# A change to a kernel

A Trainium2 kernel in Tile. Each change is traced through the code before it is run; then its result is given, and at the end why.

## The inputs

From the reference program:

~~~python
D_MODEL = 1024
BATCH = 1
SEQ = 256
DEPTH = 2
GRID_W = 64
CTX_LEN = 256
HEAD_DIM = 64
Q_BLOCK = 128
D_FF = 2816
N_MOD = 9
ROPE_BASE = 10000.0
EPS = 1e-6
NEG = -1e30
A_HEADS = 8
A_KV_HEADS = 2
A_WINDOW = 128
B_HEADS = 4
B_V_DIM = 2 * HEAD_DIM
C_HEADS = 8
C_Q_RANK = 768
C_KV_RANK = 256
C_NOPE = 64
C_ROPE = 32
C_V = 64
D_HEADS = 8
D_WIN_ROWS = 8
D_WIN_COLS = 16
N_EVEN = (DEPTH + 1) // 2
N_ODD = DEPTH // 2
AB_SPLITS = (A_HEADS * HEAD_DIM, B_HEADS * 2 * HEAD_DIM, A_KV_HEADS * HEAD_DIM, A_KV_HEADS * HEAD_DIM, B_HEADS * 2 * HEAD_DIM, B_HEADS * B_V_DIM)
AB_Q_WIDTH = AB_SPLITS[0] + AB_SPLITS[1]
AB_IN = sum(AB_SPLITS)
AB_OUT = A_HEADS * HEAD_DIM + B_HEADS * B_V_DIM
CD_SPLITS = (C_Q_RANK, D_HEADS * HEAD_DIM, C_KV_RANK + C_ROPE, D_HEADS * HEAD_DIM, D_HEADS * HEAD_DIM)
CD_Q_WIDTH = CD_SPLITS[0] + CD_SPLITS[1]
CD_IN = sum(CD_SPLITS)
CD_OUT = C_HEADS * C_V + D_HEADS * HEAD_DIM
NORM_EPS = 1e-6
D_FF_2 = 2752
A_HEADS_2 = 6
A_WIDTH = 384
def setup_inputs(seed=0):
    out = dict(first_inputs(seed))
    for name, value in second_inputs(seed + 1).items():
        if name != "x":
            out[name + "_2"] = value
    return out
def setup_inputs(seed=0):
    import zlib
    import numpy as np
    out = dict(_drawn_inputs(seed))
    spreads = {}
    factors = {'a_q_norm': 8.0,
     'a_k_norm': 8.0,
     'a_sink': 8.0,
     'b_q_norm': 4.565,
     'b_k_norm': 4.424,
     'b_lambda_q1': 6.615,
     'b_lambda_k1': 8.0,
     'b_lambda_q2': 5.075,
     'b_lambda_k2': 7.941,
     'c_q_a_norm': 8.0,
     'c_kv_a_norm': 5.801,
     'c_q_nope_norm': 8.0,
     'c_q_rope_norm': 8.0,
     'c_k_nope_norm': 8.0,
     'c_k_rope_norm': 8.0,
     'd_q_norm': 8.0,
     'd_k_norm': 8.0,
     'd_rpb': 3.79,
     'ffn1_norm_2': 2.958,
     'rwkv_k_k_2': 7.21,
     'rwkv_k_a_2': 4.365,
     'rwkv_ln_w_2': 5.464,
     'rwkv_ln_b_2': 8.0,
     'rwkv_vres_mu_2': 11.185,
     'rwkv_v0_2': 16.687,
     'dsa_kv_norm_2': 6.484,
     'ffn2_norm_2': 4.386,
     'final_norm_2': 7.886}
    for name, (base, spread) in spreads.items():
        noise = np.random.default_rng([zlib.crc32(name.encode()), seed]).standard_normal(out[name].shape)
        drawn = base * np.exp(spread * noise) if base else spread * noise
        out[name] = jnp.asarray(drawn.astype(out[name].dtype))
    for name, factor in factors.items():
        out[name] = (out[name] * factor).astype(out[name].dtype)
    return out
~~~

## The kernel

This version passes the check below. Parts that the changes do not touch are left out, as marked.

~~~python
import math
from contextlib import ExitStack
import numpy as np
import concourse.bass as bass
import concourse.tile as tile
from concourse import mybir
from concourse._compat import with_exitstack
from concourse.masks import make_identity
F32 = mybir.dt.float32
F32R = mybir.dt.float32r
I32 = mybir.dt.int32
AF = mybir.ActivationFunctionType
# ... lines 13 to 15 left out
P = 128
D = 1024
KT = D // P
S = 256
T2 = 2 * S
NF = 22
NH = NF // 2
CH = 2048
# ... lines 24 to 38 left out
TAKEN = -3.3e38
N_SLOT = 18
LANES = {"gi": 8, "gx": 4}
N_RKV = 9
BANKS = {"mm": 3, "pj": 2, "pr": 1, "ax": 2}
TURN = ("mm", "pj", "mm", "pr", "mm", "pj")
def offsets(spec):
    o, n = {}, 0
    for name, w in spec:
        o[name] = (n, n + w)
        n += w
    return o, n
ROW, ROW_N = {}, []
for spec in (ROW_SPEC[:9], ROW_SPEC[9:]):
    o, n = offsets(spec)
    ROW.update(o)
    ROW_N.append(n)
COL, COL_N = offsets(COL_SPEC)
CON, CON_N = offsets(CON_SPEC)
LAM0 = 0.8 - 0.6 * math.exp(-0.3 * 0)
class Net:
    def __init__(s, ctx, tc, a):
        s.tc, s.nc, s.a, s.ctx = tc, tc.nc, a, ctx
        nc = s.nc
        s.cst = ctx.enter_context(tc.tile_pool(name="cst", bufs=1))
        s.ps = ctx.enter_context(tc.tile_pool(name="ps", bufs=1, space=PSUM))
        s.ident = s.cst.tile([P, P], F32, name="ident")
        make_identity(nc, s.ident)
        s.ones = s.cst.tile([P, P], F32, name="ones")
        nc.vector.memset(s.ones, 1.0)
        s.side = []
        s.turn = 0
        s.sqa, s.rs, s.rcs = [None, None], [None, None], [None, None]
        s.epst = s.cst.tile([P, 1], F32, name="epst")
        nc.vector.memset(s.epst, EPS)
        s.epsg = s.cst.tile([P, 1], F32, name="epsg")
        nc.vector.memset(s.epsg, 64e-5)
        s.colt = s.cst.tile([P, COL_N], F32, name="colt")
        nc.sync.dma_start(s.colt, a["colc"])
        s.colh = s.cst.tile([P, COL_N], F32, name="colh")
# ... lines 79 to 85 stand in the diff
        s.nrm = ctx.enter_context(s.tc.tile_pool(name=name + "nrm", bufs=1))
        s.small = ctx.enter_context(s.tc.tile_pool(name=name + "small", bufs=4))
        s.hp = ctx.enter_context(s.tc.tile_pool(name=name, bufs=1))
    def bank(s, tag, n):
        return s.ps.tile([P, 512], F32, name=tag, tag=tag, bufs=BANKS[tag])[:, :n]
    def mm(s, n=512):
        s.turn = (s.turn + 1) % len(TURN)
        return s.bank(TURN[s.turn], n)
    def ax(s, n=512):
        return s.bank("ax", n)
    def raw(s, src, n):
        t = s.wraw.tile([P, CH], F32, name="wr", tag="wr")
        s.nc.sync.dma_start(t[:, :n], src)
        return t
    def chunk(s, src, n=CH, unit=P):
        t = s.raw(src, n)
        size = -(-n // unit // 4) * unit
        parts = []
        for a in range(0, n, size):
            m = min(size, n - a)
            h = s.wspl.tile([P, CH // 4], F32R, name="wh", tag="wh")
            l = s.wspl.tile([P, CH // 4], F32R, name="wl", tag="wl")
            s.split(h[:, :m], l[:, :m], t[:, a:a + m])
            parts.append((h, l))
        def w(a, m=P):
            i, a = a // size, a % size
            return tuple(v[:, a:a + m] for v in parts[i])
        return w
    def split(s, h, l, x):
        s.nc.scalar.activation(h, x, AF.Copy)
        s.nc.vector.tensor_tensor(l, x, h.bitcast(F32), OP.subtract)
    def mm3(s, out, l, r, start, stop):
        nc = s.nc
        (lh, ll), (rh, rl) = l, r
        nc.tensor.matmul(out, lh, rh, start=start, stop=False)
        nc.tensor.matmul(out, lh, rl, start=False, stop=False)
        nc.tensor.matmul(out, ll, rh, start=False, stop=stop)
    def sq_add(s, dt, u):
        nc = s.nc
        x = s.x[u][:, dt]
        if dt == 0:
            s.sqa[u] = (s.hp if u else s.cst).tile([P, S], F32, name=f"sqa{u}", tag=f"sqa{u}", bufs=1)
            nc.scalar.activation(s.sqa[u], x, AF.Square)
        else:
            t = s.nrm.tile([P, S], F32, name="sqt", tag="h1", bufs=3)
# ... lines 131 to 139 stand in the diff
        p = s.bank(tag, 2 * m) if tag else s.ax(2 * m)
        rhs = s.ones[:, 0:2] if heads == 1 else s.m_bones[:, 0:P:64]
        for t in range(m):
            nc.tensor.matmul(p[:, 2 * t:2 * t + 2], acc[:, t * P:(t + 1) * P], rhs, start=True, stop=True)
        r = s.small.tile([P, 8], F32, name="rc", tag=f"rc{tag}")[:, :2 * m] if out is None else out
        if floor is None:
            nc.scalar.activation(r, p, AF.Sqrt, bias=s.epst if eps == EPS else s.epsg, scale=1.0 / n)
        else:
            nc.scalar.activation(r, p, AF.Sqrt)
            nc.vector.tensor_scalar(r, r, floor, None, op0=OP.max)
        nc.vector.reciprocal(r, r)
        return r
    def rstd(s, acc, n, heads=1, tag=None, **kw):
        return s.spread(s.token_rstd(acc, n, heads, tag=tag, **kw), acc.shape[-1], heads, tag)
    def spread(s, r, T, heads=1, tag=None):
        nc = s.nc
        q = s.bank(tag, T) if tag else s.ax(T)
        w = P // heads
        for t in range(T // P):
            for h in range(heads):
                nc.tensor.matmul(q[h * w:(h + 1) * w, t * P:(t + 1) * P],
                                 r[:, 2 * t + h:2 * t + h + 1].to_broadcast([P, w]), s.ident,
                                 start=True, stop=True, tile_position=(0, h * w))
        return q
    def mod_setup(s):
        nc = s.nc
        s.cv = s.hp.tile([P, KT, 2], F32, name="cv")
        nc.sync.dma_start(s.cv, s.a["cT"])
        nc.scalar.activation(s.cv, s.cv, AF.Silu)
        s.bmod = s.hp.tile([P, 2, 72], F32, name="bmod")
        nc.sync.dma_start(s.bmod, s.a["bmodT"])
        s.mod = [s.hp.tile([P, 72, 2], F32, name=f"mod{l}") for l in range(2)]
    def mods(s, l, i):
        nc = s.nc
        pick = s.mp.tile([P, 2, 32], F32, name="pick", tag="pick")
        nc.gpsimd.memset(pick, 0.0)
        for u in range(2):
            nc.gpsimd.memset(pick[:, u, u:u + 1], 1.0)
        acc = [s.mp.tile([P, D], F32, name=f"macc{u}", tag=f"macc{u}") for u in range(2)]
        for k0 in range(0, KT, 2):
            w = s.mp.tile([P, CH], F32, name="wm", tag="wm", bufs=2).rearrange("p (k c) -> p k c", k=2)
            nc.sync.dma_start(w, s.a["w_mod"][l, k0 * P:(k0 + 2) * P, i * D:(i + 1) * D]
                              .rearrange("(k p) c -> p k c", p=P))
            for k in range(2):
                for u in range(2):
                    c = s.cv[:, k0 + k, u:u + 1]
                    for h in (slice(0, D // 2), slice(D // 2, D)):
                        if k0 + k == 0:
                            nc.scalar.activation(acc[u][:, h], w[:, k, h], AF.Copy, scale=c)
                        else:
                            nc.vector.scalar_tensor_tensor(acc[u][:, h], w[:, k, h], c, acc[u][:, h],
                                                           op0=OP.mult, op1=OP.add)
            if k0 + 2 < KT:
                yield
        p = s.ax(S)
        for u in range(2):
            for j in range(4):
                nc.tensor.matmul(p[32 * j:32 * j + 32], pick[:, u], acc[u][:, j * S:(j + 1) * S],
                                 start=(u == 0), stop=(u == 1), tile_position=(0, 32 * j))
        m = s.nrm.tile([P, 512], F32, name="mrow", tag="t1", bufs=2)[:, :S]
        nc.scalar.activation(m, p, AF.Copy)
        q = s.ax(S)
        for b in range(2):
            nc.tensor.transpose(q[:, b * P:(b + 1) * P], m[:, b * P:(b + 1) * P], s.ident)
        q = q.rearrange("p (b j m) -> p j b m", b=2, j=4)[:, :, :, 0:2]
        v = s.mod[l][:, 8 * i:8 * i + 8, :]
        b = s.bmod[:, l, 8 * i:8 * i + 8].rearrange("p (j b) -> p j b", b=2)
        nc.vector.tensor_tensor(v.rearrange("p (j b) m -> p j b m", b=2), q,
                                b[:, :, :, None].to_broadcast([P, 4, 2, 2]), OP.add)
        if i % 3 == 1:
            nc.vector.tensor_scalar(v, v, 1.0, None, op0=OP.add)
        if i in (2, 8):
            nc.vector.tensor_scalar(v, v, 0.5, None, op0=OP.mult)
        yield
    def tick(s):
        while s.side:
            try:
                next(s.side[0])
                return
            except StopIteration:
                s.side.pop(0)
    def drain(s):
        while s.side:
            s.tick()
    def mcol(s, l, i, dt, u):
# ... lines 225 to 231 stand in the diff
    def h_block(s, l, i, dt, u):
        nc = s.nc
        c = slice(u * S, (u + 1) * S)
        t = s.nrm.tile([P, S], F32, name="ht", tag="h1", bufs=3)
        sh, hh = s.mcol(l, i, dt, u), s.hh[:, dt, c]
        nc.vector.scalar_tensor_tensor(t, s.x[u][:, dt], s.mcol(l, i + 1, dt, u), s.rs[u], op0=OP.mult, op1=OP.mult)
        nc.scalar.activation(hh, t, AF.Identity, bias=sh)
        nc.vector.scalar_tensor_tensor(s.hl[:, dt, c], t, sh, hh.bitcast(F32), op0=OP.add, op1=OP.subtract)
    def start(s):
        nc = s.nc
        c32 = s.mp.tile([P, KT, 32], F32, name="c32")
        nc.gpsimd.memset(c32, 0.0)
        nc.gpsimd.tensor_copy(c32[:, :, 0:2], s.cv)
        gus = [(s.mm(), s.mm()), (s.mm(), s.mm()), (s.mm(), s.mm())]
        todo = []
        nc.sync.dma_start(s.x[0], s.a["xT"][0])
        with s.tc.tile_pool(name="st", bufs=1) as sp:
            for i in range(0, KT, 2):
                p = s.ax(P)
                for v in range(2):
                    w = sp.tile([P, KT, 2 * P], F32, name="ws", tag="ws", bufs=4)
                    c = v * D + i * P
                    nc.sync.dma_start(w, s.a["w_mod"][0, :, c:c + 2 * P].rearrange("(k p) c -> p k c", p=P))
                    for k in range(KT):
                        for j in range(2):
                            q = 64 * v + 32 * j
                            nc.tensor.matmul(p[q:q + 32], c32[:, k], w[:, k, j * P:(j + 1) * P],
                                             start=(k == 0), stop=(k == KT - 1), tile_position=(0, q))
                wr = sp.tile([P, 3, 2, 2 * P], F32, name="wg", tag="wg", bufs=3)
                for j in range(3):
                    nc.sync.dma_start(wr[:, j], s.a["f_gu"][0, j].rearrange("p (m c) -> p m c", m=2)[:, :, i * P:(i + 2) * P])
                m = s.nrm.tile([P, 512], F32, name="mrow", tag="t1", bufs=2)[:, :P]
                nc.scalar.activation(m, p, AF.Copy)
                q = s.ax(P)
                nc.tensor.transpose(q, m, s.ident)
                q = q.rearrange("p (v b m) -> p v b m", v=2, b=2)[:, :, :, 0:2]
                for v in range(2):
                    dt = slice(8 * v + i, 8 * v + i + 2)
                    nc.vector.scalar_tensor_tensor(s.mod[0][:, dt], q[:, v], float(v),
                                                   s.bmod[:, 0, dt, None].to_broadcast([P, 2, 2]), op0=OP.add, op1=OP.add)
                ws = []
                for u in range(2):
# ... lines 274 to 280 left out
                    if i == 0:
                        if u == 0:
                            ws = s.start_w(wr)
                        todo.append((i, ws, slice(u * S, (u + 1) * S)))
                    if i == 0 and u == 0:
                        s.start_gu(gus, *todo.pop(0))
                if i:
                    ws = s.start_w(wr)
                    todo.append((i, ws, slice(0, T2)))
                    s.start_gu(gus, *todo.pop(0))
            s.start_gu(gus, *todo.pop(0))
        return gus
    def start_w(s, wr):
        out = []
        for j in range(3):
            h, l = (s.wspl.tile([P, CH // 4], F32R, name=n, tag=n) for n in ("wh", "wl"))
            s.split(h, l, wr[:, j].rearrange("p m c -> p (m c)"))
            out.append((h, l))
        return out
    def start_gu(s, gus, i, ws, t):
        hh, hl = s.hh, s.hl
        for j, (h, l) in enumerate(ws):
            for m in range(2):
                for k in range(2):
                    c = slice((2 * m + k) * P, (2 * m + k + 1) * P)
                    s.mm3(gus[j][m][:, t], (h[:, c], l[:, c]), (hh[:, i + k, t], hl[:, i + k, t]),
                          i + k == 0 and t.start == 0, i + k == KT - 1)
    def ffn(s, gu, dn, units, upd, r=None, first=()):
        nc, tc, hh, hl = s.nc, s.tc, s.hh, s.hl
        T = units * S
        cols = [slice(0, T)]
        halves = [slice(u * S, (u + 1) * S) for u in range(units)]
        with tc.tile_pool(name="act", bufs=1) as ap:
            for half in range(2):
                acts = []
                for j in range(NH):
                    if r is not None and half * NH + j == NF - 1:
                        acts.append(s.half_act(ap, gu[NF - 1], r))
                        continue
                    if half == 0 and j < len(first):
                        g, u = first[j]
                    else:
                        w = s.chunk(gu[half * NH + j])
                        g, u = s.mm(T), s.mm(T)
                        for c in (halves if half + j == 0 else cols):
                            for m, o in ((0, g), (1, u)):
# ... lines 327 to 332 stand in the diff
                        nc.scalar.activation(sg, g, AF.Silu)
                        nc.vector.tensor_tensor(a, u, sg, OP.mult)
                    else:
                        nc.vector.tensor_tensor(a, g, r, OP.mult)
                        nc.scalar.activation(sg, a, AF.Silu)
                        t = ap.tile([P, T], F32, name="tv", tag="tv", bufs=2)
                        nc.vector.tensor_tensor(t, u, r, OP.mult)
                        nc.vector.tensor_tensor(a, t, sg, OP.mult)
                    ah = ap.tile([P, T], F32R, name="ah", tag="ah", bufs=NH + 1)
                    al = ap.tile([P, T], F32R, name="al", tag="al", bufs=NH + 1)
                    s.split(ah, al, a)
                    acts.append((ah, al))
                    if half or not first or j >= 5:
                        s.tick()
                split = half == 1 and units == 2
                for d0 in range(0, KT, 2):
                    ws = [s.chunk(dn[half, d0 + i], NH * P) for i in range(2)]
                    ps = [s.mm(T) for i in range(2)]
                    for c, i in ([(c, i) for c in halves for i in range(2)] if split and d0 == KT - 2
                                 else [(cols[0], i) for i in range(2)]):
                        for j, (ah, al) in enumerate(acts):
                            if al is None:
                                for n, v in enumerate(ws[i](j * P)):
                                    nc.tensor.matmul(ps[i][:, c], v, ah[:, c], start=False, stop=(n == 1))
                            else:
                                s.mm3(ps[i][:, c], ws[i](j * P), (ah[:, c], al[:, c]), j == 0, j == NH - 1)
                        for u in range(units):
                            if c.start <= u * S < c.stop:
                                upd(d0 + i, u, ps[i][:, u * S:(u + 1) * S], half == 1)
                    s.tick()
                    s.tick()
    def half_act(s, ap, gu, r):
        nc = s.nc
        w = s.chunk(gu[:, :KT * P], KT * P)
        p = s.mm(S)
        for k in range(KT):
            s.mm3(p, w(k * P), (s.hh[:, k, :S], s.hl[:, k, :S]), k == 0, k == KT - 1)
        a, sg, t = (ap.tile([P, S], F32, name=n, tag=n, bufs=2)[0:64] for n in ("av", "sg", "tv"))
        nc.vector.tensor_tensor(a, p[0:64], r[0:64], OP.mult)
        nc.scalar.activation(sg, a, AF.Silu)
# ... lines 373 to 375 left out
        nc.scalar.activation(ah[0:64], a, AF.Copy)
        nc.vector.tensor_tensor(ah[64:128], a, ah[0:64].bitcast(F32), OP.subtract)
        return ah, None
    def upd1(s, l, i):
        def f(dt, u, p, last):
            x = s.x[u][:, dt]
            s.nc.vector.scalar_tensor_tensor(x, p, s.mcol(l, i, dt, u), x, op0=OP.mult, op1=OP.add)
            if last:
                s.sq_add(dt, u)
                s.nxt(dt, u)
# ... lines 386 to 397 left out
    def head_norm(s, y, nh, d, gain, rope, t, w, out=None, bufs=2):
        nc = s.nc
        n = nh * d
        out = y.rearrange("p (h d) -> p h d", d=d) if out is None else out
# ... lines 402 to 409 left out
        if rope is None:
# ... lines 411 to 416 left out
        nc.vector.tensor_tensor(o3, y3, c[:, t, None, :].to_broadcast([P, nh, d]), OP.mult)
        f = d // 4
        y5 = y.rearrange("p (h a j i) -> p h a j i", a=2, j=2, i=f)
        r5 = r.rearrange("p (h a j i) -> p h a j i", a=2, j=2, i=f)
        s4 = sn[:, t].rearrange("p (a j i) -> p a j i", a=2, j=2)
        for j in range(2):
            nc.gpsimd.tensor_tensor(r5[:, :, :, j], y5[:, :, :, 1 - j],
                                    s4[:, None, :, j].to_broadcast([P, nh, 2, f]), OP.mult)
        nc.vector.tensor_tensor(out, o3, r3, OP.add)
        return y
    def rope_tables(s, tab, gain, d, name):
        nc = s.nc
        f = d // 4
        c = s.atc.tile([P, 2, d], F32, name=name + "c", tag=name + "c")
        sn = s.atc.tile([P, 2, d], F32, name=name + "s", tag=name + "s")
        nc.vector.tensor_tensor(c, tab[:, :, 0], gain[:, None, :].to_broadcast([P, 2, d]), OP.mult)
        t5 = tab[:, :, 1].rearrange("p t (a j i) -> p t a j i", a=2, j=2)
        s5 = sn.rearrange("p t (a j i) -> p t a j i", a=2, j=2)
        g4 = gain.rearrange("p (a j i) -> p a j i", a=2, j=2)
        for t in range(2):
            for j in range(2):
                nc.vector.tensor_tensor(s5[:, t, :, j], t5[:, t, :, j], g4[:, :, 1 - j], OP.mult)
        return c, sn
    def blocks_T(s, y, nb, tag="ax"):
        p = s.bank(tag, 512)
        for b in range(nb):
            s.nc.tensor.transpose(p[:, b * P:(b + 1) * P], y[:, b * P:(b + 1) * P], s.ident)
        return p[:, :nb * P].rearrange("p (b t) -> p b t", b=nb)
    def put_k(s, ke, ko, p, t):
        c = slice(t * P, (t + 1) * P)
        s.nc.scalar.activation(ke[0:64, :, c], p[0:64], AF.Copy)
        s.nc.vector.tensor_copy(ko[64:128, :, c], p[64:128])
    def zeroed(s, pool, nb, n, name):
        ke = pool.tile([P, nb, n], F32, name=name + "e", tag=name + "e")
        ko = pool.tile([P, nb, n], F32, name=name + "o", tag=name + "o")
        s.nc.gpsimd.memset(ke[64:128], 0.0)
        s.nc.gpsimd.memset(ko[0:64], 0.0)
        return ke, ko
    def in_proj(s, wd, groups, post, w):
        nc = s.nc
# ... lines 457 to 471 stand in the diff
        T = units * S
        halves = [slice(u * S, (u + 1) * S) for u in range(units)]
        for c in range(4):
            w = s.chunk(wd[c], CH, 256)
            ps = [s.mm(T) for j in range(2)]
            for t, j in ([(t, j) for t in halves for j in range(2)] if c == 3 else [(slice(0, T), j) for j in range(2)]):
                for k in range(KT):
                    s.mm3(ps[j][:, t], w(k * 256 + j * P), (yh[k][:, t], yl[k][:, t]), k == 0, k == KT - 1)
                for u in range(units):
                    if t.start <= u * S < t.stop:
                        upd(2 * c + j, u, ps[j][:, u * S:(u + 1) * S], True)
    def exps(s, w, ss, nm, scale=1.0):
        den = s.small.tile([P, 2], F32, name="den", tag="den")
        out = []
        for e, sc in enumerate(ss):
            n = sc.shape[-1]
            p = w.tile([P, 512], F32, name="pe", tag="pe", bufs=4)[:, :n]
            s.nc.scalar.activation(p, sc, AF.Exp, bias=nm[:, e:e + 1], scale=scale, accum_out=den[:, e:e + 1])
            out.append(p)
        return out, den
    def p_T(s, p, pt, t, eng):
        nk = p.shape[-1] // P
        b = s.blocks_T(p, nk)
        c = slice(t * P, (t + 1) * P)
        if eng == 0:
            s.nc.scalar.activation(pt[:, :nk, c], b, AF.Copy)
        else:
            s.nc.vector.tensor_copy(pt[:, :nk, c], b)
    def mix0(s, upd):
        nc, tc = s.nc, s.tc
        s.rw = 512
        with ExitStack() as cx:
            s.atc = cx.enter_context(tc.tile_pool(name="atc", bufs=1))
            k = s.atc
            s.rowt = k.tile([P, ROW_N[0]], F32, name="rowt")
            nc.sync.dma_start(s.rowt, s.a["row0"])
            tab = k.tile([P, 2, 2, 64], F32, name="ropeh")
            nc.sync.dma_start(tab, s.a["rope_head"])
            msk = k.tile([P, 2, P], F32, name="wmask")
            nc.sync.dma_start(msk, s.a["win_mask"])
# ... lines 512 to 537 left out
            with tc.tile_pool(name="inp", bufs=1) as w:
                def post(name, t, p):
                    n = p.shape[-1]
                    tt = t if t < 2 else None
                    if name == "bv":
                        nc.scalar.activation(vB[:, t], p, AF.Copy)
                        return
                    y = w.tile([P, 512], F32, name="yr", tag="yr", bufs=3)[:, :n]
                    nc.scalar.activation(y, p, AF.Copy)
# ... lines 547 to 552 left out
                    if name == "aq":
                        nc.scalar.activation(qA[:, :, c], b, AF.Copy)
                    elif name == "bq":
                        nc.scalar.activation(qB[:, :, c], b, AF.Copy)
# ... lines 557 to 564 left out
            with tc.tile_pool(name="att", bufs=1) as w:
# ... lines 566 to 601 left out
                for h in range(4):
                    for seg in range(2):
# ... lines 604 to 620 left out
                        p = s.ax(S)
                        for kk in range(nk):
                            nc.tensor.matmul(p, vB[:, k0 + kk, h * P:(h + 1) * P], pt[:, kk],
                                             start=(kk == 0), stop=(kk == nk - 1))
                        nc.scalar.activation(yb[:, h, seg * S:(seg + 1) * S], p, AF.Copy)
                for h in range(4):
                    sq = s.nrm.tile([P, T2], F32, name="ysq", tag="t1", bufs=2)
                    nc.scalar.activation(sq, yb[:, h], AF.Square)
                    r = s.rstd(sq, P)
                    nc.vector.scalar_tensor_tensor(yb[:, h], yb[:, h], gsub, r, op0=OP.mult, op1=OP.mult)
                    s.split(yh[:, 4 + h], yl[:, 4 + h], yb[:, h])
            s.out_proj(s.a["ab_out"], *([y[:, b] for b in range(KT)] for y in (yh, yl)), 2, upd)
    def mix1(s, upd):
        nc, tc, hh, hl = s.nc, s.tc, s.hh, s.hl
        s.rw = 256
        with ExitStack() as cx:
            s.atc = cx.enter_context(tc.tile_pool(name="atd", bufs=1))
            k = s.atc
            s.rowt = k.tile([P, ROW_N[1]], F32, name="rowt")
            nc.sync.dma_start(s.rowt, s.a["row1"])
            tab = k.tile([P, 2, 2, 32], F32, name="ropem")
            nc.sync.dma_start(tab, s.a["rope_mla"])
            rq = s.rope_tables(tab, s.row("c_q_rope_norm"), 32, "rcq")
            rk = s.rope_tables(tab, s.row("c_k_rope_norm"), 32, "rck")
            gd = k.tile([P, 64], F32, name="gd")
            nc.vector.tensor_scalar(gd, s.row("d_q_norm"), 0.125, None, op0=OP.mult)
            qC = k.tile([P, 8, S], F32, name="qC")
            kC = k.tile([P, 8, T2], F32, name="kC")
            vC = k.tile([P, 4, 512], F32, name="vC")
            qDe, qDo = s.zeroed(k, 4, S, "qD")
            kD = k.tile([P, 4, T2], F32, name="kD")
            vD = k.tile([P, 4, 512], F32, name="vD")
            krt = k.tile([P, 4, 32], F32, name="krt")
            def latent(w, c0, nb, T, gain):
                lh = w.tile([P, nb, T], F32R, name="lh")
                ll = w.tile([P, nb, T], F32R, name="ll")
                acc = s.nrm.tile([P, T], F32, name="lacc", tag="t1", bufs=2)
                for b in range(nb):
                    if b % 2 == 0:
                        wc = s.chunk(s.a["cd_t"][c0 + b // 2])
# ... lines 661 to 666 stand in the diff
                    if b == 0:
                        nc.scalar.activation(acc, p, AF.Square)
                    else:
                        t = s.nrm.tile([P, T], F32, name="lsq", tag="t1", bufs=2)
                        nc.scalar.activation(t, p, AF.Square)
                        nc.vector.tensor_tensor(acc, acc, t, OP.add)
                rc = w.tile([P, 2 * T // P], F32, name="rc")
                return lh, ll, s.token_rstd(acc, nb * P, out=rc)
            def put96(src, dst, t):
                c = slice(t * P, (t + 1) * P)
                for g in range(2):
                    p = s.ax()
                    for h in range(4):
                        nc.tensor.transpose(p[:96, h * P:(h + 1) * P], src[:, 4 * g + h, :], s.ident)
                    nc.scalar.activation(dst[:96, 4 * g:4 * g + 4, c],
                                         p[:96].rearrange("p (h t) -> p h t", h=4), AF.Copy)
            def raw_y(w, p, bufs=2, scale=1.0):
                y = w.tile([P, 512], F32, name="yr", tag="yr", bufs=bufs)[:, :p.shape[-1]]
                nc.scalar.activation(y, p, AF.Copy, scale=scale)
                return y
            with tc.tile_pool(name="inq", bufs=1) as w:
                lh, ll, rc = latent(w, 0, 6, S, "c_q_a_norm")
                pn = [s.mm(512) for t in range(2)]
                for g in range(2):
                    wc = s.chunk(s.a["c_uq"][g], 1536, 512)
                    for kk in range(3):
                        for t in range(2):
                            tt = slice(t * P, (t + 1) * P)
                            s.mm3(pn[t], (lh[:, 3 * g + kk, tt], ll[:, 3 * g + kk, tt]), wc(kk * 512, 512),
                                  g + kk == 0, g == 1 and kk == 2)
                wc = s.chunk(s.a["c_uq"][2], 1536, 256)
                for t in range(2):
                    tt = slice(t * P, (t + 1) * P)
                    q96 = w.tile([P, 8, 96], F32, name="q96", tag="q96", bufs=1)
                    y = raw_y(w, pn[t], 2, rc[:, 2 * t:2 * t + 1])
                    s.head_norm(y, 8, 64, s.row("c_q_nope_norm"), None, t, w, q96[:, :, 0:64], 1)
                    pr = s.mm(256)
                    for kk in range(6):
                        s.mm3(pr, (lh[:, kk, tt], ll[:, kk, tt]), wc(kk * 256, 256), kk == 0, kk == 5)
                    y = raw_y(w, pr, 2, rc[:, 2 * t:2 * t + 1])
                    s.head_norm(y, 8, 32, None, rq, t, w, q96[:, :, 64:96], 1)
                    put96(q96, qC, t)
            with tc.tile_pool(name="ind", bufs=1) as w:
                def post(name, t, p):
                    if name == "d2":
                        nc.scalar.activation(vD[:, t, 128:512], p, AF.Copy)
# ... lines 713 to 726 left out
                    elif name == "d1":
                        nc.scalar.activation(kD[:, :, c], s.blocks_T(dkt[t].rearrange("p h d -> p (h d)"), 4), AF.Copy)
# ... lines 729 to 732 left out
            with tc.tile_pool(name="ink", bufs=1) as w:
                lh, ll, rc = latent(w, 3, 2, T2, "c_kv_a_norm")
                wc = s.chunk(s.a["c_ukv"])
                for t in range(4):
                    tt = slice(t * P, (t + 1) * P)
                    pk, pv = s.mm(), s.mm()
                    for kk in range(2):
                        s.mm3(pk, (lh[:, kk, tt], ll[:, kk, tt]), wc(kk * 1024, 512), kk == 0, kk == 1)
                        s.mm3(pv, (lh[:, kk, tt], ll[:, kk, tt]), wc(kk * 1024 + 512, 512), kk == 0, kk == 1)
                    y = raw_y(w, pk, 2, rc[:, 2 * t:2 * t + 1])
                    nc.vector.tensor_scalar(vC[:, t], pv, rc[:, 2 * t:2 * t + 1], None, op0=OP.mult)
                    k96 = w.tile([P, 8, 96], F32, name="k96", tag="k96", bufs=1)
                    s.head_norm(y, 8, 64, s.row("c_k_nope_norm"), None, t, w, k96[:, :, 0:64], 1)
                    nc.gpsimd.tensor_copy(k96[:, :, 64:96], krt[:, t, None, :].to_broadcast([P, 8, 32]))
                    put96(k96, kC, t)
            yh, yl = s.hh, s.hl
            with tc.tile_pool(name="atu", bufs=1) as w:
                for j in range(8):
                    mla = j < 4
                    yp = s.ax(S)
                    pts = [w.tile([P, 4, S], F32, name=f"ptt{e}", tag=f"ptt{e}", bufs=2) for e in range(2)]
                    if not mla:
                        bias = [w.tile([P, 2, S], F32, name=f"bia{e}", tag="bia", bufs=2) for e in range(2)]
                        for e in range(2):
                            nc.sync.dma_start(bias[e], s.a["d_bias"][2 * (j - 4) + e])
                    for t in range(2):
                        tt = slice(t * P, (t + 1) * P)
                        sc, nm = [], s.small.tile([P, 2], F32, name="nm", tag="nm")
                        for e in range(2):
                            p = s.mm()
                            if mla:
                                nc.tensor.matmul(p, qC[:96, 2 * j + e, tt], kC[:96, 2 * j + e, :], start=True, stop=True)
                            else:
                                nc.tensor.matmul(p, (qDe, qDo)[e][:, j - 4, tt], kD[:, j - 4, :], start=True, stop=True)
                                nc.vector.tensor_tensor(p[:, :S], p[:, :S], bias[e][:, t], OP.add)
                            nc.vector.tensor_reduce(nm[:, e:e + 1], p, AX.X, OP.max, negate=True)
                            sc.append(p)
                        scale = 96 ** -0.5 if mla else 1.0
                        if mla:
                            nc.vector.tensor_scalar(nm, nm, scale, None, op0=OP.mult)
                        pe, den = s.exps(w, sc, nm, scale)
                        nc.vector.reciprocal(den, den)
                        for e in range(2):
                            nc.vector.tensor_scalar(pe[e], pe[e], den[:, e:e + 1], None, op0=OP.mult)
                            s.p_T(pe[e], pts[e], t, 0)
                    v = vC if mla else vD
                    for e in range(2):
                        r = slice(64 * e, 64 * e + 64)
                        c = slice((2 * (j % 4) + e) * 64, (2 * (j % 4) + e) * 64 + 64)
                        for kk in range(4):
                            nc.tensor.matmul(yp[r], v[:, kk, c], pts[e][:, kk], start=(kk == 0), stop=(kk == 3),
                                             tile_position=(0, 64 * e))
                    s.split(yh[:, j, :S], yl[:, j, :S], yp)
# ... lines 786 to 791 stand in the diff
        return f
    def upd2(s, scale):
        def f(dt, u, p, last):
            x = s.x[0][:, dt]
            s.nc.vector.scalar_tensor_tensor(x, p, scale, x, op0=OP.mult, op1=OP.add)
            if last:
                s.sq_add(dt, 0)
                if s.nxt:
                    s.nxt(dt, 0)
        return f
    def bones(s, rhs, tag="ax"):
        p = s.bank(tag, S)
        s.nc.tensor.matmul(p, s.m_bones, rhs, start=True, stop=True)
        return p
    def mix2(s, l, upd):
        nc, tc, hh, hl = s.nc, s.tc, s.hh[:, :, :S], s.hl[:, :, :S]
        V = nc.vector
        with ExitStack() as cx:
            k = cx.enter_context(tc.tile_pool(name="mxc", bufs=1))
            con = k.tile([P, CON_A], F32, name="con")
            sm = k.tile([P, 1536], F32, name="sm")
            def cn(n):
                a, b = CON[n]
                return con[:, a:b]
            s.m_bones = cn("bones")
            r = s.rs[0]
            rc = s.rcs[0]
            state = {}
            def blk(i):
                if i % 2 == 0:
                    state["w"] = s.chunk(s.a["w_in_t"][l, i // 2])
                p = s.bank("pj", S)
                for kk in range(KT):
                    s.mm3(p, state["w"]((i % 2 * KT + kk) * P), (hh[:, kk], hl[:, kk]), kk == 0, kk == KT - 1)
                return p
            def one(name, bufs=1):
                return k.tile([P, S], F32, name=name, tag=name, bufs=bufs)
            def lerp(p, mu, out):
                nmu = s.small.tile([P, 1], F32, name="nmu", tag="nmu")
                V.tensor_scalar(nmu, mu, -1.0, 1.0, op0=OP.mult, op1=OP.add)
# ... lines 832 to 835 left out
                nc.scalar.activation(d, t[:, 1:], AF.Copy, scale=nmu)
# ... lines 837 to 865 left out
            V.scalar_tensor_tensor(ct, ct, s.col(f"kv_norm{l}"), s.rstd(sq, P, tag="mm"), op0=OP.mult, op1=OP.mult)
            ck = k.tile([P, 2, P], F32, name="ck")
            nc.scalar.activation(ck, s.blocks_T(ct, 2, "mm"), AF.Copy)
# ... lines 869 to 871 left out
            for t in range(2):
                nk = (t + 1) * P
                tt = slice(t * P, (t + 1) * P)
                sc = tmp("sc", "gi")[:, :nk]
                for h in range(8):
                    p = s.bank("mm", nk)
                    nc.tensor.matmul(p, iq[:, h // 2, tt], (ike, iko)[h % 2][:, 0, :nk], start=True, stop=True)
# ... lines 879 to 884 left out
                V.tensor_tensor(sc[:, tt], sc[:, tt], cn("far"), OP.add)
# ... lines 886 to 891 left out
                V.tensor_tensor(bi[:, tt], bi[:, tt], cn("far"), OP.min)
# ... lines 893 to 900 left out
            for j in range(3):
                op_ = s.bank("mm", S)
                for e in range(2):
# ... lines 904 to 907 left out
                    nc.scalar.activation(ql, p, AF.Copy, scale=0.125)
# ... lines 909 to 920 left out
                    for t in range(2):
                        V.tensor_scalar(pe[t], pe[t], den[:, t:t + 1], None, op0=OP.mult)
                        b = s.blocks_T(pe[t], t + 1, "mm")
                        for m in range(t + 1):
                            nc.scalar.activation(pt[m][:, t * P:(t + 1) * P], b[:, m], AF.Copy)
# ... lines 926 to 931 left out
                    nc.scalar.activation(lat, po, AF.Copy)
# ... lines 933 to 960 left out
            wc = s.chunk(s.a["w_in_v"][l], CH, 256)
            for t in range(2):
                p = s.bank("pj", S)
                tt = slice(t * P, (t + 1) * P)
                for kk in range(KT):
                    s.mm3(p, (hh[:, kk, tt], hl[:, kk, tt]), wc(kk * 256, 256), kk == 0, kk == KT - 1)
                V.tensor_scalar(vr[:, t], p, rc[:, 2 * t:2 * t + 1], None, op0=OP.mult)
            dec = k.tile([P, 4 * S], F32, name="dec", tag="iq")
            nc.sync.dma_start(dec, s.a["con2"][:, slice(*CON["dec"])])
            for b in range(2):
# ... lines 971 to 990 left out
                V.tensor_tensor(yr, yr, s.rstd(sq, 64, 2, tag="mm"), OP.mult)
                s.split(oh[6 + b], ol[6 + b], yr)
            s.out_proj(s.a["w_out2"][l], oh, ol, 1, upd)
    def rwkv(s, l, pr, x, la, iwmv, w2, v2, cn, w, oh, ol):
# ... lines 995 to 1002 left out
        def t1(name, bufs=1):
# ... lines 1004 to 1014 left out
        def turn(name, x):
# ... lines 1016 to 1019 left out
            for c in range(2):
                for h, rr in enumerate(rows):
                    v, i = o[rr, c:4:2], p[64 * c:64 * c + 64, :, h]
                    nc.scalar.activation(v, i, AF.Copy)
# ... lines 1024 to 1043 left out
        at = t1("at")
        s.sigmoid(at, p, s.colhalf(f"a0{l}", pr))
# ... lines 1046 to 1063 left out
        V.scalar_tensor_tensor(kk, kt, s.col(f"k_k{l}", pr), s.rstd(sq, 1, 2, tag="pr", floor=1e-12),
                               op0=OP.mult, op1=OP.mult)
        t = t1("tmp")
        V.tensor_scalar(t, at, -1.0, s.col(f"k_a{l}", pr), op0=OP.add, op1=OP.mult)
        V.scalar_tensor_tensor(kt, t, 1.0, kt, op0=OP.add, op1=OP.mult)
        nc.gpsimd.tensor_tensor(at, at, di, OP.mult)
# ... lines 1070 to 1076 left out
        V.tensor_tensor(db, nat(kk), nat(at), OP.mult)
        lab = u("lab")
        nc.scalar.activation(lab, prod(db, da), AF.Copy)
# ... lines 1080 to 1084 left out
        nc.scalar.activation(X, prod(lak, vs), AF.Copy)
# ... lines 1086 to 1091 left out
        for m in range(1, 6):
# ... lines 1093 to 1095 left out
            nc.scalar.activation(z, prod(nm, tN), AF.Copy)
# ... lines 1097 to 1103 left out
        nc.scalar.activation(w1, prod(as_, tT), AF.Copy)
# ... lines 1105 to 1112 left out
        for c in range(4):
# ... lines 1114 to 1118 left out
            nc.scalar.activation(U, p, AF.Copy)
# ... lines 1120 to 1142 left out
        V.scalar_tensor_tensor(yT, yT, s.col(f"ln_w{l}", pr), s.rstd(sq, 64, 2, tag="ax", eps=64e-5),
# ... lines 1144 to 1147 left out
    def finish(s, out):
        nc = s.nc
        r = s.rs[0]
        for t in range(2):
            o = s.wraw.tile([P, CH], F32, name="wr", tag="wr")[:, :D]
            tt = slice(t * P, (t + 1) * P)
            for g in range(2):
                p = s.ax()
                for b in range(4):
                    dt = 4 * g + b
                    f = s.nrm.tile([P, P], F32, name="ff", tag="h1", bufs=3)
                    nc.vector.scalar_tensor_tensor(f, s.x[0][:, dt, tt], s.col("final_norm", dt), r[:, tt],
                                                   op0=OP.mult, op1=OP.mult)
                    nc.tensor.transpose(p[:, b * P:(b + 1) * P], f, s.ident)
                nc.scalar.activation(o[:, g * 512:(g + 1) * 512], p, AF.Copy)
            nc.sync.dma_start(out[tt], o)
@with_exitstack
def tile_net(ctx, tc, a):
    s = Net(ctx, tc, a)
    nc = s.nc
    s.x = [s.cst.tile([P, KT, S], F32, name="xx"), None]
    with ExitStack() as cx:
# ... lines 1170 to 1172 left out
        for l in range(2):
            fg, fd = a["f_gu"], a["f_dn"]
            with tc.tile_pool(name="mods1", bufs=1) as s.mp:
                gus = () if l else s.start()
                s.side = [] if l else [s.mods(0, n) for n in range(2, 9)]
                s.nxt = s.mod_h(l, 3)
                s.ffn(fg[l], fd[l], 2, s.upd1(l, 2), None, gus)
            s.nxt = s.mod_h(l, 6)
# ... lines 1181 to 1185 left out
            s.nxt = s.gain_h("ffn1_norm", 0) if l else s.mod_h(1, 0)
            with tc.tile_pool(name="mods2", bufs=1) as s.mp:
                s.ffn(fg[2 + l], fd[2 + l], 2 - l, s.upd1(l, 8))
            assert not s.side
    with ExitStack() as cx:
        s.block(cx, "b2", 3, 6)
        s.vfirst = s.hp.tile([P, 3, S], F32, name="vfirst")
        for l in range(2):
            s.nxt = s.gain_h("mix_norm", l)
            s.ffn(a["g_gu"][l], a["g_dn"][l], 1, s.upd2(0.5), s.rs[0])
            s.nxt = s.gain_h("ffn2_norm", l)
            s.mix2(l, s.upd2(1.0))
            s.nxt = None if l else s.gain_h("ffn1_norm", 1)
            s.ffn(a["g_gu"][2 + l], a["g_dn"][2 + l], 1, s.upd2(0.5), s.rs[0])
# ... lines 1200 to 1253 left out
def host_w_in(w, mv):
    r = np.arange
    z = w.shape[1] + 16
    w = np.concatenate([w, np.zeros((D, 16), w.dtype) if mv is None else mv, np.zeros((D, 1), w.dtype)], 1)
# ... lines 1258 to 1363 left out
def kernel(**inputs):
# ... lines 1365 to 1369 left out
    a["out"] = nc.dram_tensor("out_0_dram", (S, D), F32, kind="ExternalOutput").ap()
# ... lines 1371 to 1373 left out
    return r.results[0]["out_0_dram"].reshape(1, S, D)
~~~

## The check

Each version is built for the chip and then run in the instruction-level simulator with its race detector on. The run must end, and the outputs must be finite and agree with the reference within bounds. A version can fail by a data race, a semaphore race, a deadlock, NaN or inf, wrong values, a read of memory that it has not written, or a refusal by the build. The simulator fills memory that was never written with NaN and refuses most reads of bytes that still belong to an earlier tile. Tile gives a tile its slot at its first write; tiles of one tag take their slots in the order in which the code first writes them, while other ready work may be reordered; a deadlock over slots is found when the kernel is built.

## Change 1, to the kernel above

~~~diff
--- before.py
+++ after.py
@@ -79,7 +79,7 @@
         nc.vector.tensor_scalar(s.colh, s.colt, 0.5, None, op0=OP.mult)
         s.hh = s.cst.tile([P, KT, T2], F32R, name="hh")
         s.hl = s.cst.tile([P, KT, T2], F32R, name="hl")
-        s.nxt = None
+        s.nxt, s.late = None, None
     def block(s, ctx, name, n_raw, n_spl):
         s.wraw = ctx.enter_context(s.tc.tile_pool(name=name + "raw", bufs=n_raw))
         s.wspl = ctx.enter_context(s.tc.tile_pool(name=name + "spl", bufs=n_spl))
@@ -131,9 +131,20 @@
             nc.scalar.activation(t, x, AF.Square)
             nc.vector.tensor_tensor(s.sqa[u], s.sqa[u], t, OP.add)
         if dt == KT - 1:
-            s.rs[u] = s.cst.tile([P, S], F32, name=f"rs{u}", tag=f"rs{u}", bufs=1)
-            s.rcs[u] = s.cst.tile([P, 4], F32, name=f"rc{u}", tag=f"rc{u}", bufs=1)
-            nc.scalar.activation(s.rs[u], s.rstd(s.sqa[u], D, out=s.rcs[u]), AF.Copy)
+            if u and s.nxt:
+                s.late = lambda: s.norm(u)
+            else:
+                s.norm(u)
+    def norm(s, u):
+        s.rs[u] = s.cst.tile([P, S], F32, name=f"rs{u}", tag=f"rs{u}", bufs=1)
+        s.rcs[u] = s.cst.tile([P, 4], F32, name=f"rc{u}", tag=f"rc{u}", bufs=1)
+        s.nc.scalar.activation(s.rs[u], s.rstd(s.sqa[u], D, out=s.rcs[u]), AF.Copy)
+        if s.nxt:
+            s.nxt(None, u)
+    def run_late(s):
+        if s.late:
+            s.late()
+            s.late = None
     def token_rstd(s, acc, n, heads=1, eps=EPS, out=None, tag=None, floor=None):
         nc = s.nc
         m = acc.shape[-1] // P
@@ -225,7 +236,7 @@
         return s.mod[l][:, 8 * i + dt, u:u + 1]
     def mod_h(s, l, i):
         def f(dt, u):
-            if dt == KT - 1:
+            if dt is None:
                 for d in range(KT):
                     s.h_block(l, i, d, u)
         return f
@@ -327,6 +338,7 @@
                                 for k in range(KT):
                                     s.mm3(o[:, c], w((m * KT + k) * P), (hh[:, k, c], hl[:, k, c]),
                                           k == 0, k == KT - 1)
+                            s.run_late()
                     sg = ap.tile([P, T], F32, name="sg", tag="sg", bufs=2)
                     a = ap.tile([P, T], F32, name="av", tag="av", bufs=2)
                     if r is None:
@@ -457,15 +469,23 @@
         at = 0
         for name, n, tiles in groups:
             ps = {t: s.mm(n) for t in tiles}
-            for hc in range(2):
-                m = 4 * n
-                wc = s.chunk(wd[:, at:at + m], m, n)
-                at += m
+            m = 4 * n
+            def part(hc, wc, tiles):
                 for k in range(4):
                     kk = 4 * hc + k
                     for t in tiles:
                         c = slice(t * P, (t + 1) * P)
                         s.mm3(ps[t], (s.hh[:, kk, c], s.hl[:, kk, c]), wc(k * n, n), kk == 0, kk == KT - 1)
+            if s.late:
+                ws = [s.chunk(wd[:, at + hc * m:at + (hc + 1) * m], m, n) for hc in range(2)]
+                for tt in (tiles[:2], tiles[2:]):
+                    for hc in range(2):
+                        part(hc, ws[hc], tt)
+                    s.run_late()
+            else:
+                for hc in range(2):
+                    part(hc, s.chunk(wd[:, at + hc * m:at + (hc + 1) * m], m, n), tiles)
+            at += 2 * m
             for t in tiles:
                 post(name, t, ps[t])
     def out_proj(s, wd, yh, yl, units, upd):
@@ -661,6 +681,8 @@
                     p = s.mm(T)
                     for kk in range(KT):
                         s.mm3(p, wc((b % 2 * KT + kk) * P), (hh[:, kk, :T], hl[:, kk, :T]), kk == 0, kk == KT - 1)
+                    if b == 2:
+                        s.run_late()
                     g = s.col(gain, b)
                     nc.scalar.activation(lh[:, b], p, AF.Copy, scale=g)
                     nc.vector.scalar_tensor_tensor(ll[:, b], p, g, lh[:, b].bitcast(F32), op0=OP.mult, op1=OP.subtract)
@@ -786,6 +808,8 @@
             s.out_proj(s.a["cd_out"], *([y[:, b] for b in range(KT)] for y in (yh, yl)), 1, upd)
     def gain_h(s, name, l):
         def f(dt, u):
+            if dt is None:
+                return
             x, g, hh = s.x[0][:, dt], s.col(f"{name}{l}", dt), s.hh[:, dt, :S]
             s.nc.scalar.activation(hh, x, AF.Copy, scale=g)
             s.nc.vector.scalar_tensor_tensor(s.hl[:, dt, :S], x, g, hh.bitcast(F32), op0=OP.mult, op1=OP.subtract)
~~~

### Trace

1. The diff, in order.
- `__init__`: adds `s.late = None`.
- `sq_add`: at `dt == KT - 1` with `u` equal to 1 and `s.nxt` set, stores a lambda. Otherwise it calls `norm`.
- `norm`: writes `rs{u}` and `rc{u}`, takes `ax` banks, then calls `s.nxt(None, u)`.
- `run_late`: calls the lambda and clears it.
- `mod_h`: its `f` acts on `dt is None` instead of `KT - 1`, and writes `hh`/`hl` for one unit.
- `ffn`: `run_late` after each column group of a fresh gate/up pair.
- `in_proj`: with work pending, two chunks are held at once (tags `wh`, `wl`, `wr`) and the tiles go in two passes.
- `latent`: `run_late` at `b == 2`.
- `gain_h`: returns on `None`.

2. Does `in_proj` now need more weight slots than exist? With n=512, m=2048 and unit=512, so `size` is 512 and one chunk has four `wh` parts. Two chunks hold eight. Part 0 of the first chunk is read again in the second pass, after the second chunk's parts, so in this order all eight are held at once. The slot count of the first block is left out. The kernel that passes the check already holds as many in its written order: in `ffn` with `units == 2`, `half == 1` and `d0 == KT - 2`, the order is (c0,i0), (c0,i1), (c1,i0), (c1,i1). Each `NH * P` chunk has 11 units, three per part, giving four parts. Chunk 0's parts are read after chunk 1's first reads, which also takes eight live `wh`. Those slots come from the same `wspl` pool, so the new hold likely fits.

3. PSUM during the delayed norm: four `ps` tiles come from `mm`, `pj` and `pr`, which have six banks in all. `token_rstd` and `spread` take the two `ax` banks, and the Copy into `rs` reads the second. Different tags mean separate banks, and no open group is cleared by their `start=True` matmuls. Operands are the same kinds as before: ScalarE reads PSUM and writes SBUF.

4. Are the columns of unit 1 written before they are read? In `in_proj`, the first pass uses `tiles[:2]`, the second `tiles[2:]`, with `run_late` between. For tiles 0..3 the second pass reads columns 256..511 after `h_block(..., 1)` is emitted. In `ffn`, `half + j == 0` gives `halves`; `run_late` stands inside the `for c` loop, so c=0:256 is multiplied, the norm is emitted, and then c=256:512. In `latent`, the T=256 call reads only `:T`, and `run_late` at b=2 precedes the T=512 call. Program order is sound, and the semaphores follow from it.

5. Which modulation does the delayed norm apply? The stored object is `lambda: s.norm(u)`. It captures `u`, but `norm` evaluates `s.nxt` when it runs. The assignments in the first block of `tile_net` are:
- `s.nxt = s.mod_h(l, 3)`, then `s.ffn(fg[l], fd[l], 2, ...)`, at whose end dt=7, u=1 sets `s.late`.
- `s.nxt = s.mod_h(l, 6)`, before the mixer.
- `s.nxt = s.gain_h("ffn1_norm", 0) if l else s.mod_h(1, 0)`, before the ffn of `mods2`.

For l=0, the first ffn leaves the work pending under index 3. When it runs in `in_proj`, `s.nxt` is already `mod_h(0, 6)`. Unit 1 then gets `mcol(0, 6, ...)` and `mcol(0, 7, ...)` in place of 3 and 4, while unit 0 got the right pair inside the ffn. These columns exist: `mods(0, 2..8)` takes 7*4 = 28 ticks, and the first ffn gives 6 + 11 + 16 = 33. So this use gives finite, wrong values.

6. Next place: the end of `mix0`. `out_proj` runs with units 2, c=3, j=1, so dt=7, u=1 sets `s.late` again under `mod_h(0, 6)`. Then `s.nxt` becomes `mod_h(1, 0)`. The ffn of `mods2` has `first=()`, so at half 0, j=0, after the first column half, `run_late` fires and calls `h_block(1, 0, d, 1)`. It reads `s.mod[1]` columns 8..15 as the scale and 0..7 as the shift.

7. Who has written `s.mod[1]` by then? The only printed writer is `mods(1, i)`, since `start` writes only `s.mod[0]`. The line that queues `mods(1, ...)` is left out. Its place can be checked by counts. Each generator needs four ticks: three yields in the `k0` loop, where `k0 + 2 < KT` holds for 0, 2 and 4, and one at the end. Nine of them take 36, and one more tick pops the last. The `mods2` ffn gives 11 + 11 ticks from its j loops and 4*2*2 = 16 from its down loops, 38 in all. `assert not s.side` stands right behind it. The generators also allocate from `s.mp`, which is set to the open `mods2` pool for that ffn, and the `mods1` pool closed before the mixer. In the printed arrangement the nine sets are therefore produced inside this ffn.

8. Order inside that ffn: `run_late` at j=0 comes before the first `s.tick()`, which follows the first activation tile's `split`. Even after that tick only part of `mods(1, 0)` is done. So `scalar_tensor_tensor(t, s.x[1][:, dt], s.mcol(1, 1, dt, 1), ...)` reads bytes of `mod1` with no earlier write. Before the change, the call under `mod_h(1, 0)` happened at the end of this ffn, when both sets were ready, and the call for unit 1 after `mix0` used `mod[0]`.

9. The later boundary is also shifted: work pending from this ffn under `mod_h(1, 0)` would run in the l=1 ffn under `mod_h(1, 3)`, giving wrong values again. After `mix1`, `out_proj` has units 1, so nothing is left pending. In the second block all units are 0 and the norm is immediate; `gain_h` ignores `None`.

10. Weighing: slots, banks and column order close. Late evaluation of `s.nxt` does not. The mixers' context stream would be modulated wrongly in any case, but that shows only in the final comparison. The read of `mod1` ahead of its first write would stop the check earlier and depends on no schedule. One unprinted support is where layer 1's sets are queued, which the tick count and the pool support. The forecast is a read of memory never written, with wrong values as the fallback.

Verdict before the run: it reads memory that it has not written, or goes out of bounds (chance of passing: 3 in 100).

### Result

The version read memory that it had not written, or went out of bounds.

~~~text
RuntimeError: Attempt to read data for sbuf tensor mod1_100 (id: 18) accessed memory that's uninitialized
~~~

## Trying a fix

Steps 5 to 8 found it: the uninitialized tensor `mod1_100` is the `mod1` tile, read because the stored lambda looks up `s.nxt` only when `run_late` runs. The repair must bind that callback when `sq_add` defers, which also mends the wrong indices of steps 5 and 9.

~~~diff
--- before.py
+++ after.py
@@ -133,13 +133,13 @@
         if dt == KT - 1:
             if u and s.nxt:
-                s.late = lambda: s.norm(u)
+                s.late = lambda nxt=s.nxt: s.norm(u, nxt)
             else:
-                s.norm(u)
-    def norm(s, u):
+                s.norm(u, s.nxt)
+    def norm(s, u, nxt):
         s.rs[u] = s.cst.tile([P, S], F32, name=f"rs{u}", tag=f"rs{u}", bufs=1)
         s.rcs[u] = s.cst.tile([P, 4], F32, name=f"rc{u}", tag=f"rc{u}", bufs=1)
         s.nc.scalar.activation(s.rs[u], s.rstd(s.sqa[u], D, out=s.rcs[u]), AF.Copy)
-        if s.nxt:
-            s.nxt(None, u)
+        if nxt:
+            nxt(None, u)
     def run_late(s):
         if s.late:
~~~

The work left by `mix0` now runs under `mod_h(0, 6)`, whose columns the first ffn completed; the other two deferrals keep indices (0, 3) and (1, 0), and layer 1 keeps (1, 3). No tile, bank or slot is added. The remaining risk is a fault the early stop hid: left-out lines that use unit 1's columns before `run_late`. This looks unlikely. Chance of passing: 90 in 100.

The patched version passed the check.

The patched version ends with finite outputs inside the bounds, though it was not run on a chip. The patch cures the fault: each put-off norm keeps the callback in force when it was stored. It gives up no part of the change. The weight slots feared in the forecast suffice. No run tested the edits to `sq_add` and to `norm` separately, but neither works without the other.

## Why change 1 failed

The rule is Python's late attribute lookup, from the code: a lambda that captures `u` does not capture what `norm` later reads from `s`. Before the change the norm and `s.nxt(dt, u)` ran at once, before `tile_net` could reassign the callback. The fault is real on a chip too: unit 1 would be modulated by whatever bytes the unwritten tile held and, at the other places, by the wrong set.

The trace in hindsight. Steps 5 to 8 decided it, and they hold: the reassigned callback, the tick count and `run_late` ahead of the first tick. The recounts agree: 28 ticks needed against 33 given, and 36 plus one against 38. Step 7 rested on the left-out line that queues `mods(1, i)`; the message supports its inference. Step 2 had no printed slot count for the first block and inferred from the passing `ffn` that the hold fits; the patched version keeps the same two-chunk hold and passes, so that doubt closes too. The wrong index in `in_proj` has the same cause and is gone from the patched version, which stores `mod_h(l, 3)` with the work. That wrong values alone would have failed the check was not run.

To carry over. When a change puts work off in a closure, list every attribute and captured variable that its body, or a method it calls, looks up at call time, and check each for reassignment between storing and running. Then check that what the new value selects has been written by that point.
